# A change to a kernel

A Trainium2 kernel in Tile for eight cores. Each change is traced through the code before it is run; then its result is given, and at the end why.

## The inputs

From the reference program:

~~~python
D_MODEL = 1024
BATCH = 1
SEQ = 2048
DEPTH = 1
CTX_LEN = 256
GRID_W = 64
D_INNER = 2 * D_MODEL
W_POOL = D_INNER // 2
W_SSD = D_INNER - W_POOL
POOL_WINDOWS = (2, 4, 8, 16)
N_POOL_GROUPS = len(POOL_WINDOWS)
POOL_GROUP_W = W_POOL // N_POOL_GROUPS
SSD_HEADDIM = 64
SSD_HEADS = W_SSD // SSD_HEADDIM
SSD_GROUPS = 4
SSD_HEADS_PER_GROUP = SSD_HEADS // SSD_GROUPS
D_STATE = 128
D_CONV = 4
CONV_LEFT = D_CONV // 2
CHUNK = 128
N_DIR = 2
GN = SSD_GROUPS * D_STATE
CONV_DIM = W_SSD + 2 * GN
OFF_POOL_Z = W_POOL
OFF_SSD_Z = 2 * W_POOL
OFF_XBC = 2 * W_POOL + W_SSD
OFF_DT = OFF_XBC + CONV_DIM
PROJ_DIM = OFF_DT + N_DIR * SSD_HEADS
EPS = 1e-6
kernel_name = "hybrid_pool_ssd_prefix_dit_block"
_first_inputs = setup_float32
_narrow_inputs = setup_float32
~~~

The reference program's inputs, by name, type and shape, before any split over the cores:

~~~text
x: bfloat16 [1, 2048, 1024]
c: bfloat16 [1, 1024]
ctx: bfloat16 [1, 256, 1024]
c_ctx: bfloat16 [1024]
norm_w: bfloat16 [1, 1024]
w_ada: bfloat16 [1, 1024, 3072]
b_ada: bfloat16 [1, 3072]
w_in: bfloat16 [1, 1024, 5152]
conv_w: bfloat16 [1, 4, 2048]
conv_b: bfloat16 [1, 2048]
a_log: bfloat16 [1, 2, 16]
dt_bias: bfloat16 [1, 2, 16]
d_skip: bfloat16 [1, 16]
ssd_norm_w: bfloat16 [1, 1024]
pool_w: bfloat16 [1, 4, 256, 256]
pool_scale: bfloat16 [1, 1024]
w_out: bfloat16 [1, 2048, 1024]
final_norm_w: bfloat16 [1024]
~~~

## The kernel

This version passes the check below. Parts that the changes do not touch are left out, as marked.

~~~python
import ml_dtypes
import numpy as np
from concourse import bass, mybir
BF = mybir.dt.bfloat16
F32 = mybir.dt.float32
AF = mybir.ActivationFunctionType
OP = mybir.AluOpType
G8 = [list(range(8))]
ALL = ("core_a", "core_b", "hbm")
GRP = ("core_a", "core_b")
EPS = 1e-6
def input_shard_spec():
    return {
        "ctx": (None, ALL, None),
        "w_ada": (None, None, ALL),
        "b_ada": (None, ALL),
        "a_log": (None, None, GRP),
        "dt_bias": (None, None, GRP),
        "d_skip": (None, GRP),
        "pool_w": (None, GRP, None, "hbm"),
        "pool_scale": (None, ALL),
    }
def _tables():
    i = np.arange(128)
    ident = np.eye(128)
    uf = (i[:, None] <= i[None, :]).astype(np.float32)
    ub = (i[:, None] >= i[None, :]).astype(np.float32)
    cb = np.concatenate([ident, uf, ub], 1).astype(ml_dtypes.bfloat16)
    cf = np.concatenate([ident, uf, ub], 1).astype(np.float32)
    def box(n, w):
        m = np.zeros((n, n))
        for t in range(n):
            lo, hi = max(t - w // 2, 0), min(t + w - w // 2, n)
            m[lo:hi, t] = 1.0 / (hi - lo)
        return m
    pool = np.zeros((4, 128, 384))
    for g in range(4):
        w = 2 ** (g + 1)
        pool[g, :, 0:128] = np.kron(np.eye(2), box(64, w))
        pool[g, :, 128:256] = -ident
        pool[g, :, 256:384] = np.kron(np.eye(4), box(32, w))
    pool = pool.reshape(512, 384).astype(ml_dtypes.bfloat16)
# ... lines 43 to 46 left out
def kernel(tc, ins, outs):
    nc = tc.nc
    out = outs[0]
    V, S, P, T = nc.vector, nc.scalar, nc.gpsimd, nc.tensor
# ... lines 51 to 54 left out
    half_d = nc.inline_tensor(hm_np, name="half_table")
    pid = nc.partition_id()
    g = pid // 2
    half = pid % 2
    w_in = ins["w_in"]
    x_in = ins["x"]
    import contextlib
    uid = [0]
    with contextlib.ExitStack() as es:
        big = es.enter_context(tc.tile_pool(name="big", bufs=1))
        sb = es.enter_context(tc.tile_pool(name="sb", bufs=1))
        dr = es.enter_context(tc.tile_pool(name="dr", bufs=1, space=bass.MemoryType.DRAM))
        ps = es.enter_context(tc.tile_pool(name="ps", bufs=1, space=bass.MemoryType.PSUM))
        def mm_ps(name="mm"):
            return ps.tile([128, 512], F32, name=name, tag="mm", bufs=4)
        def tr_ps(name="tr", dt=BF, n=1024):
            return ps.tile([128, n], dt, name=name, tag="tr", bufs=2)
        def sm_ps(name="sm"):
            return ps.tile([128, 512], F32, name=name, tag="sm", bufs=2)
        xc = big.tile([32, 1024], BF, name="xc", offset=130144)
        nc.sync.dma_start(out=xc[:], in_=ins["ctx"][0])
        rows1 = big.tile([27, 128], BF, name="rows1", offset=147552)
        S.dma_start(out=rows1[0:8, :], in_=ins["c"][0].rearrange("(k p) -> k p", p=128))
        S.dma_start(out=rows1[8:16, :], in_=ins["c_ctx"][:].rearrange("(k p) -> k p", p=128))
        S.dma_start(out=rows1[16:24, :], in_=ins["norm_w"][0].rearrange("(k p) -> k p", p=128))
        S.dma_start(out=rows1[24:27, :], in_=ins["b_ada"][0].rearrange("(k p) -> k p", p=128))
        cb = sb.tile([128, 384], BF, name="cb")
        nc.sync.dma_start(out=cb[:], in_=cb_d[:])
        xi = [big.tile([128, 1024], BF, name=f"xi{q}", offset=52800 + 2048 * q) for q in range(2)]
        for q in range(2):
            nc.sync.dma_start(out=xi[q][:], in_=x_in[0, bass.ds(pid * 128 + q * 1024, 128), :])
        wada = big.tile([128, 8, 384], BF, name="wada", offset=124000)
        nc.sync.dma_start(out=wada[:], in_=ins["w_ada"][0].rearrange("(k p) c -> p k c", p=128))
        warm = sb.tile([1, 8], F32, name="warm")
        V.memset(warm[:], 0.0)
        S.activation(warm[:], warm[:], AF.Silu)
        ident = cb[:, 0:128]
        cf = big.tile([128, 384], F32, name="cf", offset=144480)
        wu = big.tile([128, 8, 256], BF, name="wu", offset=115808)
        wraw = big.tile([128, 8, 904], BF, name="wraw", offset=66560)
        dtb_in = sb.tile([1, 8], BF, name="dtb_in")
        nc.sync.dma_start(out=dtb_in[:], in_=ins["dt_bias"][:].rearrange("a d h -> a (d h)"))
        al_in = sb.tile([128, 8], BF, name="al_in")
        nc.sync.dma_start(out=al_in[:], in_=ins["a_log"][:].rearrange("a d h -> (a d h)").partition_broadcast(128))
        dsk_in = sb.tile([128, 4], BF, name="dsk_in")
        nc.sync.dma_start(out=dsk_in[:], in_=ins["d_skip"][0].partition_broadcast(128))
        hmask = sb.tile([128, 2], F32, name="hmask")
        nc.sync.dma_start(out=hmask[:], in_=half_d[bass.ds(half * 128, 128), :])
        nc.sync.dma_start(out=cf[:], in_=cf_d[:])
        w_k = w_in[0].rearrange("(k p) c -> p k c", p=128)
        wdt32 = big.tile([128, 8, 32], BF, name="wdt32", offset=147040)
        nc.sync.dma_start(out=wraw[:, :, 264:520], in_=w_k[:, :, bass.ds(g * 256 + 3072, 256)])
        nc.sync.dma_start(out=wraw[:, :, 520:648], in_=w_k[:, :, bass.ds(g * 128 + 4096, 128)])
        nc.sync.dma_start(out=wdt32[:], in_=w_k[:, :, 5120:5152])
        nc.sync.dma_start(out=wraw[:, :, 8:264], in_=w_k[:, :, bass.ds(g * 256 + 2048, 256)])
        rows2 = big.tile([21, 128], BF, name="rows2", offset=147808)
        cw = ins["conv_w"][0]
        cbias = ins["conv_b"][0]
        P.dma_start(
            out=rows2[0:8, :], in_=cw[:, bass.ds(g * 256, 256)].rearrange("k (j p) -> k j p", p=128)
        )
        P.dma_start(out=rows2[8:12, :], in_=cw[:, bass.ds(g * 128 + 1024, 128)])
        P.dma_start(out=rows2[12:16, :], in_=cw[:, bass.ds(g * 128 + 1536, 128)])
# ... lines 118 to 126 left out
        P.dma_start(out=rows2[20:21, :], in_=ins["pool_scale"][:])
        nwr = sb.tile([128, 256], BF, name="nwr")
# ... lines 129 to 131 left out
        cbr = sb.tile([128, 256], BF, name="cbr")
        V.memset(cbr[:], 0.0)
        P.dma_start(out=cbr[0:1, :], in_=cbias[bass.ds(g * 256, 256)].rearrange("(j p) -> j p", j=1))
        nc.sync.dma_start(out=wraw[:, :, 648:776], in_=w_k[:, :, bass.ds(g * 128 + 4608, 128)])
        wlin = big.tile([128, 2, 128], BF, name="wlin", offset=146528)
        ptab = sb.tile([128, 384], BF, name="ptab")
        ones_f = big.tile([128, 128], F32, name="ones_f", offset=146016)
        P.memset(ones_f[:], 1.0)
        ones_b = sb.tile([128, 128], BF, name="ones_b")
# ... lines 141 to 143 left out
        cols1 = sb.tile([128, 27], F32, name="cols1")
        V.tensor_copy(cols1[:], t1[:, 0:27])
        silc = sb.tile([128, 2, 8], BF, name="silc")
# ... lines 147 to 157 left out
        modo = sb.tile([128, 3, 2], F32, name="modo")
# ... lines 159 to 164 left out
        hms = big.tile([128, 9, 8, 132], BF, name="hms", offset=148576)
        hcT = big.tile([128, 8, 32], BF, name="hcT", offset=65088)
        junk = [big.tile([128, 1024], BF, name=f"junk{q}", offset=o) for q, o in ((0, 63040), (1, 140384))]
        xn = [big.tile([128, 1024], BF, name=f"xn{q}", offset=56896 + 2048 * q) for q in range(3)]
        ss = [sb.tile([128, 1], F32, name=f"ss{q}") for q in range(3)]
        rs = [sb.tile([128, 1], F32, name=f"rs{q}") for q in range(3)]
        def rsqrt(dst, x, n=2):
            np_, w = x.shape[0], x.shape[1]
            uid[0] += 1
            hx = sb.tile([128, w], F32, name=f"rq_h{uid[0]}", tag=f"rq_h{w}", bufs=2)
            y = sb.tile([128, w], F32, name=f"rq_y{uid[0]}", tag=f"rq_y{w}", bufs=2)
            t = sb.tile([128, w], F32, name=f"rq_t{uid[0]}", tag=f"rq_t{w}", bufs=2)
            hx, y, t = hx[0:np_, :], y[0:np_, :], t[0:np_, :]
            I32 = mybir.dt.int32
            V.tensor_scalar(y.bitcast(I32), x.bitcast(I32), -0.5, 1597463007.0, OP.mult, OP.add)
            V.tensor_scalar(hx, x, -0.5, None, OP.mult)
            for i in range(n):
                if w == 1:
                    V.scalar_tensor_tensor(t, y, hx, y, OP.mult, OP.mult)
                else:
                    V.tensor_tensor(t, y, y, OP.mult)
                    V.tensor_tensor(t, t, hx, OP.mult)
                V.scalar_tensor_tensor(dst if i == n - 1 else y, t, 1.5, y, OP.add, OP.mult)
        def norm_rows(src, dst, np_, j):
            if j == 0:
                V.scalar_tensor_tensor(
                    junk[1][0:np_, :], src, 1.0 / 1024.0, src, OP.mult, OP.mult, accum_out=ss[j][0:np_, :]
                )
            else:
                S.activation(junk[0][0:np_, :], src, AF.Square, scale=1.0 / 32.0, accum_out=ss[j][0:np_, :])
            V.tensor_scalar(ss[j][0:np_, :], ss[j][0:np_, :], EPS, None, OP.add)
            rsqrt(rs[j][0:np_, :], ss[j][0:np_, :])
            V.tensor_scalar(dst, src, rs[j][0:np_, :], None, OP.mult)
# ... lines 198 to 223 left out
        modv = sb.tile([128, 24, 2], F32, name="modv")
        hmA = big.tile([128, 8, 8, 132], BF, name="hmA", offset=0)
        hmB = big.tile([128, 8, 8, 132], BF, name="hmB", offset=16896)
        hmc = big.tile([128, 8, 8, 32], BF, name="hmc", offset=132192)
        with tc.collective(
            replica_groups=G8, shared_outs=[modv[:], hmA[:], hmc[:]], sems=3, stream="in"
        ) as cc:
# ... lines 231 to 247 left out
            )
            cc.wait_inc(cc.sems[0], i0, acquire=[modv[:]])
            cc.wait_inc(cc.sems[1], i1, acquire=[hmc[:]])
            cc.wait_inc(cc.sems[2], i2, acquire=[hmA[:]])
        sh_b = sb.tile([128, 8, 2], BF, name="sh_b")
        V.tensor_copy(sh_b[:], modv[:, 0:8, :])
        A = sb.tile([128, 2, 8], F32, name="A")
# ... lines 255 to 260 left out
        wctx = big.tile([128, 8, 384], BF, name="wctx", offset=81024)
        wdtc = big.tile([128, 8, 8], BF, name="wdtc", offset=148064)
        wlat = big.tile([128, 8, 904], BF, name="wlat", offset=101344)
# ... lines 264 to 268 left out
        S.dma_start(out=wu[:], in_=w_k[:, :, bass.ds(g * 256, 256)])
        S.dma_start(out=wlin[:], in_=ins["pool_w"][0, 0].rearrange("(k p) c -> p k c", p=128))
        S.dma_start(out=wraw[:, :, 776:904], in_=w_k[:, :, bass.ds(pid * 128 + 1024, 128)])
        S.dma_start(out=ptab[:], in_=pool_d[bass.ds(g * 128, 128), :])
        wo = big.tile([128, 16, 1024], BF, name="wo", offset=33792)
# ... lines 274 to 276 left out
        hmn = big.tile([128, 8, 256], BF, name="hmn", offset=136288)
# ... lines 278 to 293 left out
        bcol = sb.tile([128, 5, 2], F32, name="bcol")
# ... lines 295 to 305 left out
        brow_zs = sb.tile([128, 264], BF, name="brow_zs")
        V.memset(brow_zs[:], 0.0)
        V.tensor_copy(brow_zs[0:1, 8:264], brow_ps[0:1, 16:272])
        dtrow = sb.tile([1, 2, 8], F32, name="dtrow")
# ... lines 310 to 317 left out
        dtb = sb.tile([128, 2, 8], F32, name="dtb")
        V.tensor_copy(dtb[:], dtb_ps[:, 0:16])
        hal = sb.tile([128, 8, 4], BF, name="hal")
# ... lines 321 to 324 left out
        cols2 = sb.tile([128, 21], F32, name="cols2")
        V.tensor_copy(cols2[:], t2[:, 0:21])
        diag = big.tile([128, 16, 128], BF, name="diag", offset=97248)
# ... lines 328 to 333 left out
        diagd = sb.tile([128, 4, 128], BF, name="diagd")
        dsk = sb.tile([128, 4], F32, name="dsk")
# ... lines 336 to 338 left out
        a8 = sb.tile([128, 8], F32, name="a8")
        grow = sb.tile([128, 1024], BF, name="grow")
        for kk in range(2):
            gp = mm_ps("gp")
            for k in range(4):
                dg = big.tile([128, 128], BF, name=f"dg{kk}{k}", offset=142432 + 256 * (k % 2))
# ... lines 345 to 347 left out
        uT = [big.tile([128, 1027], BF, name=f"uT{t}", offset=87296 + 2080 * t) for t in range(4)]
        uTc = [big.tile([128, 259], BF, name=f"uTc{t}", offset=95616 + 544 * t) for t in range(3)]
# ... lines 350 to 362 left out
        dtv = sb.tile([128, 10, 8], F32, name="dtv")
        zs = sb.tile([128, 8, 256], BF, name="zs")
# ... lines 365 to 380 left out
        dta = sb.tile([128, 10, 8], F32, name="dta")
        e_ = sb.tile([128, 10, 8], F32, name="e_")
        lg = sb.tile([128, 10, 8], F32, name="lg")
        po = sb.tile([128, 10, 8], F32, name="po")
        mk = sb.tile([128, 10, 8], mybir.dt.uint32, name="mk")
        dt = sb.tile([128, 10, 8], F32, name="dt")
        adt = sb.tile([128, 10, 8], F32, name="adt")
        V.scalar_tensor_tensor(dta[:], dtv[:], -1.0, dtv[:], OP.mult, OP.max)
        S.activation(a8[:], al_in[:], AF.Exp)
        S.activation(e_[:], dta[:], AF.Exp, scale=-1.0)
        S.activation(lg[:], e_[:], AF.Ln, bias=1.0)
        V.tensor_scalar(po[:], e_[:], 1.0 / 3.0, -0.5, OP.mult, OP.add)
        V.tensor_tensor(po[:], po[:], e_[:], OP.mult)
        V.scalar_tensor_tensor(po[:], po[:], 1.0, e_[:], OP.add, OP.mult)
        V.tensor_scalar(mk[:], e_[:], 0.0078125, None, OP.is_lt)
        V.copy_predicated(lg[:], mk[:], po[:])
        V.scalar_tensor_tensor(dt[:], dtv[:], 0.0, lg[:], OP.max, OP.add)
        V.scalar_tensor_tensor(
            adt[:], dt[:], -1.0, a8[:].unsqueeze(1).broadcast_to([128, 10, 8]), OP.mult, OP.mult
        )
        ac_ps = sm_ps("ac_ps")
        acv = ac_ps[:, 0:80].rearrange("p (c m) -> p c m", m=8)
        T.matmul(acv[:, :, 0:4], cf[:, 128:256], adt[:, :, 0:4], start=True, stop=True)
        T.matmul(acv[:, :, 4:8], cf[:, 256:384], adt[:, :, 4:8], start=True, stop=True)
        T.matmul(ac_ps[:, 80:160], ones_f[:], adt[:].rearrange("p c m -> p (c m)"), start=True, stop=True)
        ac = sb.tile([128, 20, 8], F32, name="ac")
        V.tensor_copy(ac[:], ac_ps[:, 0:160])
        tot = ac[:, 10:20, :]
        dcy = sb.tile([128, 10, 8], F32, name="dcy")
        S.activation(dcy[:], tot, AF.Exp)
        tmp = sb.tile([128, 10, 8], F32, name="tmp")
        wst = sb.tile([128, 10, 8], F32, name="wst")
        V.tensor_tensor(tmp[:], tot, ac[:, 0:10, :], OP.subtract)
        V.tensor_scalar(tmp[:], tmp[:], 0.0, None, OP.min)
        S.activation(wst[:], tmp[:], AF.Exp)
        V.tensor_tensor(wst[:], wst[:], dt[:], OP.mult)
        tots = sb.tile([128, 8, 8], F32, name="tots")
        V.tensor_copy(tots[:, :, 0:4], tot[:, 9:1:-1, 0:4])
        V.tensor_copy(tots[:, :, 4:8], tot[:, 2:10, 4:8])
        aft = sb.tile([128, 9, 8], F32, name="aft")
        V.memset(aft[:, 0, :], 0.0)
        for i in range(8):
            V.tensor_tensor(aft[:, i + 1, :], aft[:, i, :], tots[:, i, :], OP.add)
        S.activation(aft[:], aft[:], AF.Exp)
        wend = sb.tile([128, 8, 8], F32, name="wend")
        V.tensor_tensor(wend[:, :, 0:4], aft[:, 7::-1, 0:4], wst[:, 2:10, 0:4], OP.mult)
        V.tensor_tensor(wend[:, :, 4:8], aft[:, 0:8, 4:8], wst[:, 2:10, 4:8], OP.mult)
        lnd = sb.tile([128, 8, 8], F32, name="lnd")
        acl = sb.tile([128, 8, 8], F32, name="acl")
        V.tensor_scalar(lnd[:], dt[:, 2:10, :], 1e-38, None, OP.max)
        S.activation(lnd[:], lnd[:], AF.Ln)
        V.tensor_tensor(acl[:], ac[:, 2:10, :], lnd[:], OP.subtract)
        acT_ps = ps.tile([128, 512], F32, name="acT_ps", tag="sm", bufs=2)
        T.transpose(acT_ps[0:64, 0:128], ac[:, 2:10, :].rearrange("p c m -> p (c m)"), cf[:, 0:128])
        acT = sb.tile([64, 128], F32, name="acT")
        V.tensor_copy(acT[:], acT_ps[0:64, 0:128])
        eaT = big.tile([64, 128], BF, name="eaT", offset=148192)
        S.activation(eaT[:], acT[:], AF.Exp)
        ea_d = dr.tile([64, 128], BF, name="ea_d")
        nc.sync.dma_start(out=ea_d[:], in_=eaT[:])
        ac_d = dr.tile([64, 128], F32, name="ac_d")
# ... lines 442 to 444 left out
        P.tensor_copy(hms[:, 8, 0, 131:132], wo[:, 15, 0:1])
        with tc.collective(replica_groups=G8, shared_outs=[hmB[:]], sems=1, stream="in2") as cc:
            i3 = cc.remote_dma_broadcast_einops(
                hmB[:].rearrange("p r k t -> p r (k t)"),
                hf[:, 1:9, :],
                remote_sem=cc.sems[0],
                rearrange="R p S f -> S p R f",
            )
            cc.wait_inc(cc.sems[0], i3, acquire=[hmB[:]])
        for q in range(2):
            for t in range(4):
# ... lines 456 to 464 left out
                if t < 3:
                    V.tensor_scalar(
                        uT[t][:, 2 + 512 * q : 514 + 512 * q], pl[:], bcol[:, t, 0:1], None, OP.add
                    )
                else:
                    S.activation(
                        uT[t][:, 2 + 512 * q : 514 + 512 * q], pl[:], AF.Identity, bias=bcol[:, t, 0:1]
                    )
        ph = sm_ps("ph")
        for t in range(4):
            for k in range(8):
                T.matmul(
                    ph[:, t * 4 : t * 4 + 3],
                    wlat[:, k, ccols[t] : ccols[t] + 128],
                    hal[:, k, 0:3],
                    start=(k == 0),
                    stop=(k == 7),
                )
            V.tensor_scalar(
                uT[t][:, 0:2], ph[:, t * 4 : t * 4 + 2], bcol[:, t, 0:1], hmask[:, 0:1], OP.add, OP.mult
            )
            V.tensor_scalar(
                uT[t][:, 1026:1027], ph[:, t * 4 + 2 : t * 4 + 3], bcol[:, t, 0:1], hmask[:, 1:2], OP.add, OP.mult
            )
        sc_o = [66560 + 4096 * i for i in range(5)] + [124000, 128096, 164960]
        SC = [big.tile([128, 2, 8, 128], BF, name=f"SC{i}", offset=sc_o[i]) for i in range(8)]
        def decay(i):
            AR = big.tile([128, 8, 128], F32, name=f"AR{i}", offset=132192 + 4096 * (i % 2))
            nc.sync.dma_start(
                out=AR[:].rearrange("p m l -> p (m l)"),
                in_=ac_d[i * 8 : i * 8 + 8, :].rearrange("m l -> (m l)").partition_broadcast(128),
            )
            nc.sync.dma_start(
                out=SC[i][:, 1].rearrange("p m l -> p (m l)"),
                in_=ea_d[i * 8 : i * 8 + 8, :].rearrange("m l -> (m l)").partition_broadcast(128),
            )
            seg = big.tile([128, 8, 128], F32, name=f"seg{i}", offset=((140384, 148576) if i < 4 else (87296, 91392))[i % 2])
            for m in range(8):
                V.tensor_scalar(
                    seg[:, m, :], AR[:, m, :], acl[:, i, m : m + 1], lnd[:, i, m : m + 1], OP.subtract, OP.min
                )
            S.activation(SC[i][:, 0], seg[:], AF.Exp)
        for i in range(4):
            decay(i)
        BT = sb.tile([128, 10, 128], BF, name="BT")
        CT = sb.tile([128, 8, 128], BF, name="CT")
        xt = sb.tile([128, 10, 256], BF, name="xt")
        Bt = sb.tile([128, 10, 128], BF, name="Bt")
        def conv_ch(t, src, o, n, dst):
            pv = mm_ps("pv")
            for k in range(4):
                T.matmul(pv[:, 0:n], diag[:, t * 4 + k, :], src[:, o + k : o + k + n], start=(k == 0), stop=(k == 3))
            S.activation(dst, pv[:, 0:n], AF.Silu, bias=cbcol[t])
        def conv_tok(src, o, i):
            pv = mm_ps("pvt")
            for t in range(2):
                for k in range(4):
                    T.matmul(
# ... lines 523 to 525 left out
                        start=(k == 0),
                        stop=False,
                    )
                T.matmul(
                    pv[:, t * 128 : t * 128 + 128],
                    ones_b[:],
                    cbr[:, t * 128 : t * 128 + 128],
                    start=False,
                    stop=True,
                )
            S.activation(xt[:, i, :], pv[:, 0:256], AF.Silu)
        conv_ch(2, uTc[2], 0, 256, BT[:, 0:2, :])
        for i in range(2):
# ... lines 539 to 544 left out
        for j in range(2):
            tb = tr_ps("tb")
            for i in range(5):
                T.transpose(tb[:, i * 128 : i * 128 + 128], BT[:, j * 5 + i, :], ident)
            V.tensor_copy(Bt[:, j * 5 : j * 5 + 5, :], tb[:, 0:640])
        def weigh(eng, dst, i, w):
            eng.tensor_tensor(
                dst.rearrange("p (d h c) -> p d h c", d=2, h=4),
                xt[:, i, :].rearrange("p (h c) -> p h c", h=4).unsqueeze(1).broadcast_to([128, 2, 4, 64]),
                w.rearrange("p (d h) -> p d h", d=2).unsqueeze(3).broadcast_to([128, 2, 4, 64]),
                OP.mult,
            )
        xw = [
            big.tile([128, 512], BF, name=f"xw{i}", offset=(119904 + 1024 * i if i < 2 else 152672 + 1024 * (i - 2)))
            for i in range(10)
        ]
        for i in range(10):
            weigh(P if i >= 2 else V, xw[i][:], i, wst[:, i, :])
        hctx = sb.tile([128, 512], F32, name="hctx")
        def bcast8(ap):
            return ap.unsqueeze(2).broadcast_to([128, 8, 64])
        def v8(ap):
            return ap.rearrange("p (m c) -> p m c", m=8)
        with tc.high_priority():
            for s_ in range(2):
                pst = sm_ps("pst")
                T.matmul(pst[:, 0:256], Bt[:, s_, :], xw[s_][:, 0:256], start=True, stop=True)
                T.matmul(pst[:, 256:512], Bt[:, 1 - s_, :], xw[1 - s_][:, 256:512], start=True, stop=True)
                if s_ == 0:
                    V.tensor_copy(hctx[:], pst[:])
                else:
                    dcx = sb.tile([128, 8], F32, name="dcx")
                    V.tensor_copy(dcx[:, 0:4], dcy[:, 1, 0:4])
                    V.tensor_copy(dcx[:, 4:8], dcy[:, 0, 4:8])
                    V.tensor_tensor(v8(hctx[:]), v8(hctx[:]), bcast8(dcx[:]), OP.mult)
                    V.tensor_tensor(hctx[:], hctx[:], pst[:], OP.add)
            wsel = sb.tile([128, 8, 4], F32, name="wsel")
            asel = sb.tile([128, 4], F32, name="asel")
            V.tensor_copy(wsel[:], wend[:, :, bass.ds(half * 4, 4)])
            V.tensor_copy(asel[:], aft[:, 8, bass.ds(half * 4, 4)])
            zend = mm_ps("zend")
            for i in range(8):
                xe = big.tile([128, 256], BF, name=f"xe{i}", offset=162912 + 512 * (i % 2))
                V.tensor_tensor(
                    xe[:].rearrange("p (h c) -> p h c", h=4),
                    xt[:, 2 + i, :].rearrange("p (h c) -> p h c", h=4),
                    wsel[:, i, :].unsqueeze(2).broadcast_to([128, 4, 64]),
                    OP.mult,
                )
                T.matmul(zend[:, 0:256], Bt[:, 2 + i, :], xe[:], start=(i == 0), stop=(i == 7))
            htmp = sb.tile([128, 512], F32, name="htmp")
            esel = sb.tile([128, 256], BF, name="esel")
            V.tensor_tensor(
                htmp[:, 0:256].rearrange("p (h c) -> p h c", h=4),
                hctx[:, bass.ds(half * 256, 256)].rearrange("p (h c) -> p h c", h=4),
                asel[:].unsqueeze(2).broadcast_to([128, 4, 64]),
                OP.mult,
            )
            V.tensor_tensor(esel[:], htmp[:, 0:256], zend[:, 0:256], OP.add)
            ercv = big.tile([128, 8, 256], BF, name="ercv", offset=119904)
            with tc.collective(replica_groups=G8, shared_outs=[ercv[:]], sems=1, stream="st") as cc:
                inc = cc.remote_dma_broadcast_einops(
                    ercv[:], esel[:], remote_sem=cc.sems[0], repeat="R p f -> S p R f"
                )
                cc.wait_inc(cc.sems[0], inc, acquire=[ercv[:]])
        for k in range(8):
            V.tensor_scalar(wlat[:, k, 776:904], wraw[:, k, 776:904], A[:, 0, k : k + 1], None, OP.mult)
        zp = sb.tile([128, 2048], BF, name="zp")
        def nat(a, n):
            return half * (2 * n) + n * a if a < 2 else (1 - half) * (2 * n) + n * (a - 2)
        for a in range(4):
            src = hmA if a < 2 else hmB
            pz = mm_ps("pzp")
            for k in range(8):
# ... lines 619 to 624 left out
                )
            S.activation(zp[:, bass.ds(nat(a, 512), 512)], pz[:], AF.Silu, bias=bcol[:, 4, 0:1])
        wuT = big.tile([128, 2, 1024], BF, name="wuT", offset=119904)
        for cc_ in range(2):
            tw = tr_ps(f"tw{cc_}")
            for k in range(8):
                T.transpose(
                    tw[:, k * 128 : k * 128 + 128], wu[:, k, cc_ * 128 : cc_ * 128 + 128], ident
                )
            S.copy(wuT[:, cc_, :], tw[:])
        wul = big.tile([128, 8, 128], BF, name="wul", offset=160864)
        for kk in range(2):
# ... lines 637 to 652 left out
        vA = big.tile([128, 16, 128], BF, name="vA", offset=115808)
        for b in range(4):
            src, r0 = (hmA if b < 2 else hmB), (b % 2) * 4
            pv = mm_ps("pva")
            for j in range(4):
                for k in range(8):
                    T.matmul(
                        pv[:, j * 128 : j * 128 + 128],
                        src[:, r0 + j, k, 0:128],
                        wul[:, k, :],
                        start=(k == 0),
                        stop=(k == 7),
                    )
            S.copy(vA[:, b * 4 : b * 4 + 4, :], pv[:])
        for i in range(4, 6):
            decay(i)
        def masked(i):
            gps = sm_ps("gps")
            T.matmul(gps[:, 0:128], BT[:, 2 + i, :], CT[:, i, :], start=True, stop=True)
            Gm = big.tile([128, 2, 128], BF, name=f"Gm{i}", offset=163936 + 512 * (i % 2))
            V.tensor_tensor(
                Gm[:],
                gps[:, 0:128].unsqueeze(1).broadcast_to([128, 2, 128]),
                cb[:, 128:384].rearrange("p (d l) -> p d l", d=2),
                OP.mult,
            )
            sv = SC[i][:, 0].rearrange("p (d h) l -> p d h l", d=2)
            V.tensor_tensor(sv, sv, Gm[:].unsqueeze(2).broadcast_to([128, 2, 4, 128]), OP.mult)
            (P if i >= 4 else V).tensor_tensor(
                SC[i][:, 1], SC[i][:, 1], CT[:, i : i + 1, :].broadcast_to([128, 8, 128]), OP.mult
            )
        for i in range(6):
            masked(i)
        dcp = sb.tile([128, 8, 8], F32, name="dcp")
        V.tensor_copy(dcp[:, :, 0:4], dcy[:, 2:10, 0:4])
        V.tensor_copy(dcp[:, :, 4:8], dcy[:, 9:1:-1, 4:8])
        hb = big.tile([128, 8, 512], BF, name="hb", offset=144480)
        with tc.high_priority():
            hcur = sb.tile([128, 512], F32, name="hcur0", tag="hcur", bufs=2)
            V.tensor_copy(hcur[:], hctx[:])
            oth = g * 2 + 1 - half
            V.tensor_copy(
                hcur[:].rearrange("p (d c) -> p d c", d=2)[:, bass.ds(1 - half, 1), :],
                ercv[:, bass.ds(oth, 1), :],
            )
            for s_ in range(8):
                P.tensor_copy(hb[:, s_, 0:256], hcur[:, 0:256])
                P.tensor_copy(hb[:, 7 - s_, 256:512], hcur[:, 256:512])
                if s_ == 7:
                    break
                pst = sm_ps("pst")
                T.matmul(pst[:, 0:256], Bt[:, 2 + s_, :], xw[2 + s_][:, 0:256], start=True, stop=True)
                T.matmul(pst[:, 256:512], Bt[:, 9 - s_, :], xw[9 - s_][:, 256:512], start=True, stop=True)
                hnew = sb.tile([128, 512], F32, name=f"hcur{s_ + 1}", tag="hcur", bufs=2)
                V.tensor_tensor(v8(hnew[:]), v8(hcur[:]), bcast8(dcp[:, s_, :]), OP.mult)
                V.tensor_tensor(hnew[:], hnew[:], pst[:], OP.add)
                hcur = hnew
        for i in range(6, 8):
            decay(i)
            masked(i)
        rb = big.tile([128, 64, 32], BF, name="rb", offset=0)
        nv = big.tile([128, 64, 32], BF, name="nv", offset=4096)
        tB = big.tile([128, 16, 128], BF, name="tB", offset=8192)
        psnd = big.tile([128, 2, 8, 128], BF, name="psnd", offset=16896)
        prcv = big.tile([128, 2, 8, 128], BF, name="prcv", offset=20992)
        def pool_branch():
            for b in range(4):
                for half_, dst in ((0, rb), (1, nv)):
                    pr = mm_ps("pr")
                    for j in range(4):
                        T.matmul(
                            pr[:, j * 128 : j * 128 + 128],
                            vA[:, b * 4 + j, :],
                            ptab[:, half_ * 128 : half_ * 128 + 128],
                            start=True,
                            stop=True,
                        )
                    o = dst[:, :, bass.ds(nat(b, 8), 8)].rearrange("p c r -> p r c")
                    i_ = pr[:].rearrange("p (r c) -> p r c", r=8)
                    if half_ == 0:
                        V.tensor_copy(o, i_)
                    else:
                        S.copy(o, i_)
            for b8 in range(2):
                tb = tr_ps("tbp")
                for b in range(8):
                    c0 = (b8 * 8 + b) * 4
                    T.transpose(
                        tb[:, b * 128 : b * 128 + 128],
                        rb[:, c0 : c0 + 4, :].rearrange("p c r -> p (c r)"),
                        ident,
                    )
                V.tensor_copy(tB[:, b8 * 8 : b8 * 8 + 8, :], tb[:])
            for a in range(4):
                pf = mm_ps("pf")
                for b in range(4):
                    c0 = a * 16 + b * 4
                    T.matmul(
                        pf[:, b * 128 : b * 128 + 128],
                        ident,
                        nv[:, c0 : c0 + 4, :].rearrange("p c r -> p (c r)"),
                        start=True,
                        stop=False,
                    )
                    T.matmul(
                        pf[:, b * 128 : b * 128 + 128], tB[:, a * 4 + b, :], ptab[:, 256:384], start=False, stop=True
                    )
                for h in range(2):
                    V.scalar_tensor_tensor(
# ... lines 762 to 765 left out
                        cols2[:, 20:21],
                        zp[:].rearrange("p (h q s c) -> p h c q s", h=2, q=2, c=64)[:, h, a * 16 : a * 16 + 16],
                        OP.mult,
                        OP.mult,
                    )
            with tc.collective(replica_groups=G8, shared_outs=[prcv[:]], sems=1, stream="po") as cc:
                inc = cc.remote_dma_broadcast_einops(
                    prcv[:], psnd[:], remote_sem=cc.sems[0], rearrange="R p q S t -> S p q R t"
                )
                cc.wait_inc(cc.sems[0], inc, acquire=[prcv[:]])
        pool_branch()
        xo = [big.tile([128, 1024], BF, name=f"xo{q}", offset=25088 + 2048 * q) for q in range(2)]
        for q in range(2):
            for h in range(2):
                nc.sync.dma_start(
                    out=xo[q][h * 64 : h * 64 + 64, :],
                    in_=x_in[0, bass.ds(pid * 64 + (h * 1024 + q * 512), 64), :],
                )
        fw = big.tile([128, 1024], BF, name="fw", offset=29184)
        nc.sync.dma_start(out=fw[:], in_=ins["final_norm_w"][:].partition_broadcast(128))
        def ssd_chunk(i, snd):
            py = sm_ps("py")
            for h in range(4):
                o_ = py[:, h * 64 : h * 64 + 64]
                xh = xt[:, 2 + i, h * 64 : h * 64 + 64]
                T.matmul(o_, diagd[:, h, :], xh, start=True, stop=False)
                for d in range(2):
                    m = d * 4 + h
                    T.matmul(o_, SC[i][:, 0, m, :], xh, start=False, stop=False)
                    T.matmul(o_, SC[i][:, 1, m, :], hb[:, i, m * 64 : m * 64 + 64], start=False, stop=(d == 1))
            gt = big.tile([128, 256], BF, name=f"gt{i}", offset=31232 + 512 * (i % 2))
            V.tensor_tensor(gt[:], py[:, 0:256], zs[:, i, :], OP.mult)
            jg = big.tile([128, 256], BF, name=f"jg{i}", offset=32256)
            gs = sb.tile([128, 2], F32, name="gs", tag="gs", bufs=2)
            S.activation(jg[:], gt[:], AF.Square, scale=1.0 / 16.0, accum_out=gs[:, 0:1])
            V.tensor_scalar(gs[:, 0:1], gs[:, 0:1], EPS, None, OP.add)
            rsqrt(gs[:, 1:2], gs[:, 0:1])
            V.scalar_tensor_tensor(gt[:], gt[:], gs[:, 1:2], nwr[:], OP.mult, OP.mult)
            tg = tr_ps("tg")
            for t in range(2):
                T.transpose(tg[:, t * 128 : t * 128 + 128], gt[:, t * 128 : t * 128 + 128], ident)
            j = i % 4
            S.copy(
                snd[:, :, 2 * j : 2 * j + 2, :].rearrange("p c s t -> p c (s t)"),
                tg[:, 0:256].rearrange("p (c l) -> p c l", c=2),
            )
        def out_pool(q):
            po_ = [mm_ps("po") for _ in range(2)]
            for n in range(2):
                T.matmul(po_[n][:], ident, xo[q][:, n * 512 : n * 512 + 512], start=True, stop=False)
                for r in range(8):
                    T.matmul(po_[n][:], prcv[:, q, r, :], wo[:, r, n * 512 : n * 512 + 512], start=False, stop=False)
            return po_
        def finish(q, rcv, po_):
            jk = big.tile([128, 1024], BF, name=f"jk{q}", offset=140384)
            ot = big.tile([128, 1024], BF, name=f"ot{q}", offset=(142432, 138336)[q])
            pn = rcv[:].rearrange("p c r t -> p c (r t)")
            for n in range(2):
                for gg in range(4):
                    for c in range(2):
                        T.matmul(
                            po_[n][:],
                            pn[:, c, gg * 128 : gg * 128 + 128],
                            wo[:, 8 + gg * 2 + c, n * 512 : n * 512 + 512],
                            start=False,
                            stop=(gg == 3 and c == 1),
                        )
            fs = sb.tile([128, 2], F32, name=f"fs{q}")
            fr = sb.tile([128, 2], F32, name=f"fr{q}")
            for n in range(2):
                S.activation(
                    jk[:, n * 512 : n * 512 + 512], po_[n][:], AF.Square, scale=1.0 / 32.0, accum_out=fs[:, n : n + 1]
                )
            V.scalar_tensor_tensor(fr[:, 0:1], fs[:, 0:1], EPS, fs[:, 1:2], OP.add, OP.add)
            rsqrt(fr[:, 1:2], fr[:, 0:1])
            for n in range(2):
                V.scalar_tensor_tensor(
                    ot[:, n * 512 : n * 512 + 512],
                    po_[n][:],
                    fr[:, 1:2],
                    fw[:, n * 512 : n * 512 + 512],
                    OP.mult,
                    OP.mult,
                )
            og = big.tile([128, 8, 1024], BF, name=f"og{q}", offset=(66560, 144480)[q])
            with tc.collective(replica_groups=G8, shared_outs=[og[:]], sems=1, stream=f"out{q}") as cc:
                inc = cc.remote_dma_broadcast_einops(og[:], ot[:], remote_sem=cc.sems[0], repeat="R p f -> S p R f")
                cc.wait_inc(cc.sems[0], inc, acquire=[og[:]])
            o_v = out[0].rearrange("(h q r t) d -> h q t r d", h=2, q=2, r=8)
            for h in range(2):
                nc.sync.dma_start(out=o_v[h, q], in_=og[h * 64 : h * 64 + 64, :, :])
        acc = [out_pool(q) for q in range(2)]
        rcvs = []
        for q in range(2):
            snd = big.tile([128, 2, 8, 64], BF, name=f"snd{q}", offset=12288 + 2048 * q)
            rcv = big.tile([128, 2, 8, 64], BF, name=f"rcv{q}", offset=160864 + 2048 * q)
            for i in range(4):
                ssd_chunk(q * 4 + i, snd)
            with tc.collective(replica_groups=G8, shared_outs=[rcv[:]], sems=1, stream=f"ss{q}") as cc:
                inc = cc.remote_dma_broadcast_einops(
                    rcv[:], snd[:], remote_sem=cc.sems[0], rearrange="R p c S t -> S p c R t"
                )
                cc.wait_inc(cc.sems[0], inc, acquire=[rcv[:]])
            rcvs.append(rcv)
        for q in range(2):
            finish(q, rcvs[q], acc[q])
~~~

## The check

Each version is built for the chip and then run in the instruction-level simulator with its race detector on. The run must end, and the outputs must be finite and agree with the reference within bounds. A version can fail by a data race, a semaphore race, a deadlock, NaN or inf, wrong values, a read of memory that it has not written, or a refusal by the build. The simulator fills memory that was never written with NaN and refuses most reads of bytes that still belong to an earlier tile. Tile gives a tile its slot at its first write; tiles of one tag take their slots in the order in which the code first writes them, while other ready work may be reordered; a deadlock over slots is found when the kernel is built. The race detector takes semaphore waits and drains, with what follows from them, as order. Queue order serves between TensorE's matmuls and transposes, except in the row-tile case below; on another engine it does not order a compute instruction's write after an earlier compute instruction's read, whatever the distance. It also counts as data races, when nothing orders them, two engines on one PSUM bank and 32-partition quadrant, reads included; two matmuls from different row tiles of one tiling mode into one bank and quadrant; and two Pool instructions in which different Q7 cores both read or both write the same 16 partitions, the cores being counted from each operand's start partition. A wait on an engine's compute instruction covers its earlier compute instructions. Most reads of SBUF or PSUM bytes last written under another tensor's name are refused, padding included.

## Change 1, to the kernel above

~~~diff
--- before.py
+++ after.py
@@ -1,6 +1,7 @@
 import ml_dtypes
 import numpy as np
 from concourse import bass, mybir
+from concourse.libnrt import PhysicalAddress, get_dma_mask_from_physical, logical_to_physical_core_id
 BF = mybir.dt.bfloat16
 F32 = mybir.dt.float32
 AF = mybir.ActivationFunctionType
@@ -488,8 +489,10 @@
             )
         sc_o = [66560 + 4096 * i for i in range(5)] + [124000, 128096, 164960]
         SC = [big.tile([128, 2, 8, 128], BF, name=f"SC{i}", offset=sc_o[i]) for i in range(8)]
+        ar_o = [132192, 136288, 140384, 144480, 148576, 87296, 91392, 132192]
+        segs = {}
         def decay(i):
-            AR = big.tile([128, 8, 128], F32, name=f"AR{i}", offset=132192 + 4096 * (i % 2))
+            AR = big.tile([128, 8, 128], F32, name=f"AR{i}", offset=ar_o[i])
             nc.sync.dma_start(
                 out=AR[:].rearrange("p m l -> p (m l)"),
                 in_=ac_d[i * 8 : i * 8 + 8, :].rearrange("m l -> (m l)").partition_broadcast(128),
@@ -498,13 +501,14 @@
                 out=SC[i][:, 1].rearrange("p m l -> p (m l)"),
                 in_=ea_d[i * 8 : i * 8 + 8, :].rearrange("m l -> (m l)").partition_broadcast(128),
             )
-            seg = big.tile([128, 8, 128], F32, name=f"seg{i}", offset=((140384, 148576) if i < 4 else (87296, 91392))[i % 2])
             for m in range(8):
                 V.tensor_scalar(
-                    seg[:, m, :], AR[:, m, :], acl[:, i, m : m + 1], lnd[:, i, m : m + 1], OP.subtract, OP.min
-                )
-            S.activation(SC[i][:, 0], seg[:], AF.Exp)
-        for i in range(4):
+                    AR[:, m, :], AR[:, m, :], acl[:, i, m : m + 1], lnd[:, i, m : m + 1], OP.subtract, OP.min
+                )
+            segs[i] = AR
+        def decay_exp(i):
+            S.activation(SC[i][:, 0], segs[i][:], AF.Exp, bias=zc[:])
+        for i in range(5):
             decay(i)
         BT = sb.tile([128, 10, 128], BF, name="BT")
         CT = sb.tile([128, 8, 128], BF, name="CT")
@@ -592,7 +596,7 @@
                     OP.mult,
                 )
                 T.matmul(zend[:, 0:256], Bt[:, 2 + i, :], xe[:], start=(i == 0), stop=(i == 7))
-            htmp = sb.tile([128, 512], F32, name="htmp")
+            htmp = sb.tile([128, 256], F32, name="htmp")
             esel = sb.tile([128, 256], BF, name="esel")
             V.tensor_tensor(
                 htmp[:, 0:256].rearrange("p (h c) -> p h c", h=4),
@@ -664,8 +668,13 @@
                         stop=(k == 7),
                     )
             S.copy(vA[:, b * 4 : b * 4 + 4, :], pv[:])
-        for i in range(4, 6):
+        zc = sb.tile([128, 1], F32, name="zc")
+        V.tensor_scalar(zc[:], zp[:, bass.ds(nat(3, 512), 1)], 0.0, 0.0, OP.min, OP.max)
+        for i in range(5):
+            decay_exp(i)
+        for i in range(5, 8):
             decay(i)
+            decay_exp(i)
         def masked(i):
             gps = sm_ps("gps")
             T.matmul(gps[:, 0:128], BT[:, 2 + i, :], CT[:, i, :], start=True, stop=True)
@@ -681,8 +690,6 @@
             (P if i >= 4 else V).tensor_tensor(
                 SC[i][:, 1], SC[i][:, 1], CT[:, i : i + 1, :].broadcast_to([128, 8, 128]), OP.mult
             )
-        for i in range(6):
-            masked(i)
         dcp = sb.tile([128, 8, 8], F32, name="dcp")
         V.tensor_copy(dcp[:, :, 0:4], dcy[:, 2:10, 0:4])
         V.tensor_copy(dcp[:, :, 4:8], dcy[:, 9:1:-1, 4:8])
@@ -707,8 +714,7 @@
                 V.tensor_tensor(v8(hnew[:]), v8(hcur[:]), bcast8(dcp[:, s_, :]), OP.mult)
                 V.tensor_tensor(hnew[:], hnew[:], pst[:], OP.add)
                 hcur = hnew
-        for i in range(6, 8):
-            decay(i)
+        for i in range(8):
             masked(i)
         rb = big.tile([128, 64, 32], BF, name="rb", offset=0)
         nv = big.tile([128, 64, 32], BF, name="nv", offset=4096)
@@ -783,32 +789,39 @@
                 )
         fw = big.tile([128, 1024], BF, name="fw", offset=29184)
         nc.sync.dma_start(out=fw[:], in_=ins["final_norm_w"][:].partition_broadcast(128))
-        def ssd_chunk(i, snd):
-            py = sm_ps("py")
-            for h in range(4):
-                o_ = py[:, h * 64 : h * 64 + 64]
-                xh = xt[:, 2 + i, h * 64 : h * 64 + 64]
-                T.matmul(o_, diagd[:, h, :], xh, start=True, stop=False)
-                for d in range(2):
-                    m = d * 4 + h
-                    T.matmul(o_, SC[i][:, 0, m, :], xh, start=False, stop=False)
-                    T.matmul(o_, SC[i][:, 1, m, :], hb[:, i, m * 64 : m * 64 + 64], start=False, stop=(d == 1))
-            gt = big.tile([128, 256], BF, name=f"gt{i}", offset=31232 + 512 * (i % 2))
-            V.tensor_tensor(gt[:], py[:, 0:256], zs[:, i, :], OP.mult)
-            jg = big.tile([128, 256], BF, name=f"jg{i}", offset=32256)
-            gs = sb.tile([128, 2], F32, name="gs", tag="gs", bufs=2)
-            S.activation(jg[:], gt[:], AF.Square, scale=1.0 / 16.0, accum_out=gs[:, 0:1])
-            V.tensor_scalar(gs[:, 0:1], gs[:, 0:1], EPS, None, OP.add)
-            rsqrt(gs[:, 1:2], gs[:, 0:1])
-            V.scalar_tensor_tensor(gt[:], gt[:], gs[:, 1:2], nwr[:], OP.mult, OP.mult)
-            tg = tr_ps("tg")
-            for t in range(2):
-                T.transpose(tg[:, t * 128 : t * 128 + 128], gt[:, t * 128 : t * 128 + 128], ident)
-            j = i % 4
-            S.copy(
-                snd[:, :, 2 * j : 2 * j + 2, :].rearrange("p c s t -> p c (s t)"),
-                tg[:, 0:256].rearrange("p (c l) -> p c l", c=2),
-            )
+        def ssd_round(q, snd):
+            gts = []
+            gs = sb.tile([128, 2, 4], F32, name="gs", tag="gs", bufs=2)
+            for j in range(4):
+                i = q * 4 + j
+                py = sm_ps("py")
+                for h in range(4):
+                    o_ = py[:, h * 64 : h * 64 + 64]
+                    xh = xt[:, 2 + i, h * 64 : h * 64 + 64]
+                    T.matmul(o_, diagd[:, h, :], xh, start=True, stop=False)
+                    for d in range(2):
+                        m = d * 4 + h
+                        T.matmul(o_, SC[i][:, 0, m, :], xh, start=False, stop=False)
+                        T.matmul(
+                            o_, SC[i][:, 1, m, :], hb[:, i, m * 64 : m * 64 + 64], start=False, stop=(d == 1)
+                        )
+                gt = big.tile([128, 256], BF, name=f"gt{i}", offset=31232 + 512 * j)
+                V.tensor_tensor(gt[:], py[:, 0:256], zs[:, i, :], OP.mult)
+                jg = big.tile([128, 256], BF, name=f"jg{i}", offset=33280)
+                S.activation(jg[:], gt[:], AF.Square, scale=1.0 / 16.0, accum_out=gs[:, 0, j : j + 1])
+                gts.append(gt)
+            V.tensor_scalar(gs[:, 0, :], gs[:, 0, :], EPS, None, OP.add)
+            rsqrt(gs[:, 1, :], gs[:, 0, :])
+            for j in range(4):
+                gt = gts[j]
+                V.scalar_tensor_tensor(gt[:], gt[:], gs[:, 1, j : j + 1], nwr[:], OP.mult, OP.mult)
+                tg = tr_ps("tg")
+                for t in range(2):
+                    T.transpose(tg[:, t * 128 : t * 128 + 128], gt[:, t * 128 : t * 128 + 128], ident)
+                S.copy(
+                    snd[:, :, 2 * j : 2 * j + 2, :].rearrange("p c s t -> p c (s t)"),
+                    tg[:, 0:256].rearrange("p (c l) -> p c l", c=2),
+                )
         def out_pool(q):
             po_ = [mm_ps("po") for _ in range(2)]
             for n in range(2):
@@ -849,8 +862,29 @@
                 )
             og = big.tile([128, 8, 1024], BF, name=f"og{q}", offset=(66560, 144480)[q])
             with tc.collective(replica_groups=G8, shared_outs=[og[:]], sems=1, stream=f"out{q}") as cc:
-                inc = cc.remote_dma_broadcast_einops(og[:], ot[:], remote_sem=cc.sems[0], repeat="R p f -> S p R f")
-                cc.wait_inc(cc.sems[0], inc, acquire=[og[:]])
+                for arm in tc.SwitchCoreId([mybir.EngineType.Pool]):
+                    base = arm.logical - arm.logical % 8
+                    r = arm.logical % 8
+                    ph = logical_to_physical_core_id(base, arm.node_id_4, trn_type="TRN2")
+                    pa = PhysicalAddress.from_phys(ph, node_id=arm.node_id_4)
+                    cc.remote_dma(
+                        og[:, r, :],
+                        ot[:],
+                        remote_sem=cc.sems[0],
+                        pid=pa.pnc,
+                        routing_id=pa.rid,
+                        dma_engine_mask=get_dma_mask_from_physical(arm.pa.phys, ph),
+                    )
+                    if r == 0:
+                        n = sum(
+                            bin(
+                                get_dma_mask_from_physical(
+                                    logical_to_physical_core_id(base + k, arm.node_id_4, trn_type="TRN2"), ph
+                                )
+                            ).count("1")
+                            for k in range(8)
+                        )
+                        cc.wait_inc(cc.sems[0], n, acquire=[og[:]])
             o_v = out[0].rearrange("(h q r t) d -> h q t r d", h=2, q=2, r=8)
             for h in range(2):
                 nc.sync.dma_start(out=o_v[h, q], in_=og[h * 64 : h * 64 + 64, :, :])
@@ -859,8 +893,7 @@
         for q in range(2):
             snd = big.tile([128, 2, 8, 64], BF, name=f"snd{q}", offset=12288 + 2048 * q)
             rcv = big.tile([128, 2, 8, 64], BF, name=f"rcv{q}", offset=160864 + 2048 * q)
-            for i in range(4):
-                ssd_chunk(q * 4 + i, snd)
+            ssd_round(q, snd)
             with tc.collective(replica_groups=G8, shared_outs=[rcv[:]], sems=1, stream=f"ss{q}") as cc:
                 inc = cc.remote_dma_broadcast_einops(
                     rcv[:], snd[:], remote_sem=cc.sems[0], rearrange="R p c S t -> S p c R t"
~~~

### Trace

1. Hunks in order.
 - Import: three address helpers.
 - `decay`: AR0..AR7 take offsets from `ar_o`. The `seg` tiles go, the subtract is in place, and the Exp moves to `decay_exp` with bias `zc`. Five decays run early.
 - `htmp`: 512 to 256 columns.
 - After `vA`: `zc`, `decay_exp(0..4)`, then decay and exp for 5..7.
 - All eight `masked` calls move behind the `hb` loop.
 - `ssd_chunk` becomes `ssd_round`: four `gt`, one `gs` of [128,2,4], `jg` at 33280.
 - `finish`: the broadcast of `ot` is replaced by a per-core switch with `cc.remote_dma` and a wait in one arm.
 - The call site uses `ssd_round(q, snd)`.

2. AR bytes. An AR is 8·128·4 = 4096 bytes.
 - AR0 132192..136288 lies on `hmc`, and AR1 136288..140384 on `hmn`.
 - AR2 140384..144480 lies on `junk1` and `dg`, where `seg0` stood.
 - AR3 144480..148576 lies on `cf`, `ones_f`, `wlin` (146528..147040), `wdt32`, `rows1`, `rows2`, `wdtc` and `eaT`.
 - AR4 148576..152672 lies on `hms`, where `seg1` stood.
 - AR5 87296 and AR6 91392 (to 95488) lie on `uT`, and AR7 on AR0.

3. Does AR3 destroy `wlin` before it is read? No read of `wlin` is printed; it presumably sits in lines 637 to 652, after `wuT`, so later in the code than `decay(3)`. A tile whose bytes overlap an older tile gets them only when the older tile's accessors are done. The kernel relies on this elsewhere: `wuT` at 119904 is written in code before `ercv[:, bass.ds(oth, 1), :]` is read from the same bytes, and SC0 covers `wraw`, which is read later for `wlat[:, k, 776:904]`. So AR3 is held back rather than overwriting.

4. Can that hold close a cycle? AR3 would wait for the `wlin` reader, which needs `wuT`, which needs `ercv` released by the `hcur0` copy, which needs `esel` and the "st" collective. None of these reads AR, `segs` or SC. Then `decay_exp(3)` needs AR3 and `zc`. `hb` (144480..152672) needs AR3 and AR4 released, so exp 3 and 4. The chain ends there. `hcur2` needs `hcur0` released by the `hb` copies, further down the same chain. No cycle appears.

5. `zc`. It reads `zp[:, bass.ds(nat(3, 512), 1)]`. With half = 0 that is column 1024 + 512 = 1536, with half = 1 it is 512, in both cases the first column written by trip a = 3. `min` with 0 then `max` with 0 gives 0. An F32 [128,1] bias is legal for ACTIVATE. `decay_exp` uses `zc` only in calls placed after its definition. `zp` needs `hmB` and `mm` slots, not any exp. AR7 waits for AR0's exp, issued earlier.

6. In-place subtract: out and in are the identical slice `AR[:, m, :]`, with `acl` and `lnd` as F32 pointer scalars, both [128,1]. The Trainium skill warns of partial overlap in the two-port mode; an exact overlap has each port write only the elements it read. Values equal the old `seg`.

7. `masked` after the `hb` loop. The `sm` order becomes pst ×7, gps ×8, then py. `hb` needs exps, not `masked`, so no slot wait runs backwards. SC6 and SC7 receive both halves in `decay` and `decay_exp` before `masked`. Gm offsets alternate between 163936 and 164448, up to 164960, which is SC7's start. Nothing collides.

8. `htmp`: its printed uses are `htmp[:, 0:256]`, which fits.

9. `ssd_round`. `gt` runs at 31232, 31744, 32256, 32768 and ends at 33280; `jg` ends at 33792, where `wo` begins; `fw` ends at 31232. `gs[:, 0, :]` has shape [128,4], so `rsqrt` takes the branch w != 1: y·y, times −0.5x, then (t + 1.5)·y, the same formula. All four accum columns are written at j = 0..3 before EPS is added. The new `rq_*4` tags are 16 bytes wide, outweighed by the 1024 bytes freed from `htmp`. For q = 1, gt4 at 31232 waits for gt0's transposes. Each `py` bank finishes one head's group before the next `start=True`. `po_` holds the four `mm` slots, and the round uses only `sm` and `tr`. Values hold.

10. `finish`, old form: `repeat="R p f -> S p R f"` gave every core S all eight rows R of `og`, and each core waited before its output DMA.

11. `finish`, new form. With base = `arm.logical - arm.logical % 8`, logical 0 for eight cores, core 0 sends to 0, core 3 sends `og[:, 3, :]` to 0, core 7 sends `og[:, 7, :]` to 0. `pa` is always built from `ph`, the base core's physical id. The wait stands under `if r == 0`, with n summed over the masks of k = 0..7 toward that core. Core 0 therefore receives rows 0..7 of 1024 bf16 and waits for the sum. The count agrees with the senders if each engine posts one increment, which the Trainium skill does not say for this call.

12. What do cores 1..7 hold in `og`? Nothing targets them: no `remote_dma` has another pid, and no local instruction writes `og`. Yet the unchanged lines after the collective, `for h in range(2): nc.sync.dma_start(out=o_v[h, q], in_=og[h * 64 : h * 64 + 64, :, :])`, lie outside the switch and run on every core. On core 3, `og0` covers 66560..82944, exactly SC0..SC3, last written under those names by `masked`. `og1` covers 144480..160864, last written as `hb` and `xw2`..`xw9`.

13. Does any line close that? The `acquire=[og[:]]` is only in the r = 0 arm. `shared_outs=[og[:]]` names the tile for the collective but writes no data on a core that receives none. There is no `If` on the core around the output DMAs. A check of only core 0's output would not excuse the read itself, since such reads are refused in the run. Part of `finish` is counted as left out in the source, but these lines are printed.

14. Weighing. The decay, exp and ssd changes follow through. The fault is in `finish`: seven cores read an `og` that nobody wrote there, so the bytes still belong to SC0..SC3. That is certain on every schedule if the simulator runs those cores with its ownership check. The forecast is a refused read of another tile's bytes at the q = 0 output DMA on a core other than 0. The doubt is whether opening the collective already hands `og` its bytes on all cores and only core 0's output is compared.

Verdict before the run: it reads memory that it has not written, or goes out of bounds (chance of passing: 36 in 100).

### Result

The version read memory that it had not written, or went out of bounds.

~~~text
concourse.bass_interp.WorkerFailure: Worker process crashed during simulation: 2 (exit code 1), 3 (exit code 1), 4 (exit code 1), 5 (exit code 1), 6 (exit code 1), 7 (exit code 1), 8 (exit code 1)
Worker 2 raised RuntimeError: Attempt to read data for sbuf tensor og0_2026 (id: 221) accessed memory that's potentially conflicting with
- SC0_855 (line 491, id: 110)
- SC1_856 (line 491, id: 111)
- SC2_857 (line 491, id: 112)
- SC3_858 (line 491, 
~~~

## Trying a fix

Steps 12 to 14 found this fault: workers 2 to 8 would be cores 1 to 7, worker 2's refused tensor is og0, and SC0 to SC3 are its earlier owners; the message is cut there. Guarding the output DMAs keeps the gather to core 0.

~~~diff
--- before.py
+++ after.py
@@ -887,6 +887,7 @@
                         cc.wait_inc(cc.sems[0], n, acquire=[og[:]])
             o_v = out[0].rearrange("(h q r t) d -> h q t r d", h=2, q=2, r=8)
-            for h in range(2):
-                nc.sync.dma_start(out=o_v[h, q], in_=og[h * 64 : h * 64 + 64, :, :])
+            with tc.If(pid < 1):
+                for h in range(2):
+                    nc.sync.dma_start(out=o_v[h, q], in_=og[h * 64 : h * 64 + 64, :, :])
         acc = [out_pool(q) for q in range(2)]
         rcvs = []
~~~

Only core 0, which receives all eight rows, now reads og0 and og1. Its read follows the arm's join and waits for the largest announced count; the other arms are padded. The main risk is a check that compares out on every core, since cores 1 to 7 no longer write it. A wrong mask count or the new conditional could also show a fault that the crash hid. Chance of passing: 60 in 100.

The patched version passed the check.

The run confirms that the refused reads are gone once only core 0 runs the output DMAs, and that the check accepts a version whose other seven cores write nothing to `out`; the patched version was not run on a chip. The patch cures the fault and keeps the gather. Like change 1 itself, it leaves cores 1 to 7 without the full copy of `out` that the kernel before the change gave them, so a caller that reads those copies would need all eight rows sent there. What the `tc.If` costs in overlap was not tested.

## Why change 1 failed

The check states the deciding rule: most reads of SBUF or PSUM bytes last written under another tensor's name are refused, and the output DMA's read of `og` is one of them. Before the change the broadcast protected these output DMAs, because it wrote all eight rows of `og` on every core, under its own name. Neither `acquire=[og[:]]` nor `shared_outs=[og[:]]` writes a byte.

On a chip (not run) the failing version would store stale bytes on those seven cores, of SC0 to SC3 for q = 0 and of `hb` and `xw2` to `xw9` for q = 1; whether that harms depends on whether their `out` is used.

The trace in hindsight. The forecast was right. Step 12 decided it and holds: no `remote_dma` targets the other seven cores, yet the output DMAs run on all.

The result settles the doubt in step 14: opening the collective with `shared_outs=[og[:]]` does not give `og` its bytes.

Step 11 is loose where it says that core 0 "waits for the sum": in this kernel `cc.wait_inc` declares the count, and the later accesses to `og`, and the end of the kernel, wait for it.

Steps 3 and 4 rested on a guess about left-out lines, as `wlin`'s reader is not printed. The increment count in step 11 was also left open; the patched version keeps those lines and passed. No second fault showed. Step 1 is wrong that all eight `masked` calls move: those for 6 and 7 already stood behind the `hb` loop. Step 13 is wrong that part of `finish` is left out: it is printed whole.

To carry over. When a broadcast to all cores becomes a send to one, check every unguarded read of the destination on the other cores: either a local write or a send from some core fills those bytes under that tile's name before the read, or the read must be kept to the core that receives.
